# Reordered matmul issue in the chunked GLA step, and a shorter first half of the closing normalisation

A Trainium2 kernel in Tile, reviewed for correctness before it was run.

## The reference

~~~python
import jax, jax.numpy as jnp
from jax import lax
import numpy as np
D_MODEL = 1024
BATCH = 1
SEQ = 512
DEPTH = 2
GLA_HEADS = 4
GLA_DK = 64
GLA_DV = 128
GLA_GATE_RANK = 16
GLA_GATE_TAU = 16.0
GLA_CHUNK = 64
DSA_HEADS = 8
DSA_HD = 64
IDX_HEADS = 4
IDX_HD = 64
TOPK_MAX = 256
Q_BLOCK = 128
ROPE_THETA = 500000.0
ROPE_FRAC_DIV = 4
SGU_CHUNK = 128
SGU_GROUPS = 8
SGU_WIDTH = D_MODEL
D_FF = 2816
CONV_W = 3
EPS = 1e-6
LN_EPS = 1e-5
A_WIDTH = GLA_HEADS * GLA_DV
B_WIDTH = DSA_HEADS * DSA_HD
IN_WIDTHS = (
    GLA_HEADS * GLA_DK,
    GLA_HEADS * GLA_DK,
    GLA_HEADS * GLA_DV,
    A_WIDTH,
    GLA_GATE_RANK,
    DSA_HEADS * DSA_HD,
    DSA_HD,
    DSA_HD,
    IDX_HEADS * IDX_HD,
    IDX_HD,
    IDX_HEADS,
)
IN_WIDTH = sum(IN_WIDTHS)
N_EVEN = (DEPTH + 1) // 2
N_ODD = DEPTH // 2
kernel_name = "hybrid_gla_dsa_sgu_convffn"
def rmsnorm(x, g):
    xf = x.astype(jnp.float32)
    y = xf * lax.rsqrt(jnp.mean(xf * xf, axis=-1, keepdims=True) + EPS)
    return (y * g.astype(jnp.float32)).astype(x.dtype)
def layernorm(x, g, b):
    xf = x.astype(jnp.float32)
    mu = jnp.mean(xf, axis=-1, keepdims=True)
    xc = xf - mu
    y = xc * lax.rsqrt(jnp.mean(xc * xc, axis=-1, keepdims=True) + LN_EPS)
    return (y * g.astype(jnp.float32) + b.astype(jnp.float32)).astype(x.dtype)
def split_cols(a, widths):
    out, start = [], 0
    for w in widths:
        out.append(a[..., start:start + w])
        start += w
    return out
def rope_partial(x, pos):
    d = x.shape[-1]
    rd = d // ROPE_FRAC_DIV
    half = rd // 2
    inv = jnp.power(ROPE_THETA, -(jnp.arange(half, dtype=jnp.float32) * 2.0 / rd))
    ang = pos[:, None] * inv[None, :]
    cos = jnp.cos(ang)[:, None, :].astype(x.dtype)
    sin = jnp.sin(ang)[:, None, :].astype(x.dtype)
    x1, x2, rest = x[..., :half], x[..., half:rd], x[..., rd:]
    return jnp.concatenate([x1 * cos - x2 * sin, x2 * cos + x1 * sin, rest], axis=-1)
def gla_chunked(q, k, v, log_a):
    Bn, T, H, dk = q.shape
    dv = v.shape[-1]
    C = GLA_CHUNK
    N = T // C
    def chunks(a):
        return a.astype(jnp.float32).reshape(Bn, N, C, H, a.shape[-1]).transpose(0, 3, 1, 2, 4)
    qf = chunks(q) * (dk ** -0.5)
    kf, vf, la = chunks(k), chunks(v), chunks(log_a)
    b = jnp.cumsum(la, axis=3)
    b_last = b[:, :, :, -1:]
    b_mid = b[:, :, :, C // 2:C // 2 + 1]
    att = jnp.einsum('bhnid,bhnjd->bhnij', qf * jnp.exp(b - b_mid), kf * jnp.exp(b_mid - b))
    att = att * jnp.tril(jnp.ones((C, C), jnp.float32))
    o_intra = jnp.einsum('bhnij,bhnjd->bhnid', att, vf)
    dS = jnp.einsum('bhncd,bhnce->bhnde', kf * jnp.exp(b_last - b), vf)
    decay = jnp.exp(b_last[:, :, :, 0])
    def step(S, inp):
        dec, ds = inp
        return dec[..., None] * S + ds, S
    S0 = jnp.zeros((Bn, H, dk, dv), jnp.float32)
    _, S_prev = lax.scan(step, S0, (jnp.moveaxis(decay, 2, 0), jnp.moveaxis(dS, 2, 0)))
    S_prev = jnp.moveaxis(S_prev, 0, 2)
    o_inter = jnp.einsum('bhncd,bhnde->bhnce', qf * jnp.exp(b), S_prev)
    o = o_intra + o_inter
    return o.transpose(0, 2, 3, 1, 4).reshape(Bn, T, H, dv)
def dsa_attention(q, k, v, iq, ik, iw, topk):
    Bn, T, Hq, d = q.shape
    di = ik.shape[-1]
    NB = T // Q_BLOCK
    key_pos = jnp.arange(T, dtype=jnp.int32)
    ikf = ik.astype(jnp.float32)
    def to_blocks(a):
        return jnp.moveaxis(a.reshape((Bn, NB, Q_BLOCK) + a.shape[2:]), 1, 0)
    q_pos = key_pos.reshape(NB, Q_BLOCK)
    def one_block(args):
        qb, iqb, iwb, qp = args
        s_idx = jnp.einsum('bqhd,bsd->bqhs', iqb.astype(jnp.float32), ikf) * (di ** -0.5)
        score = jnp.einsum('bqh,bqhs->bqs', iwb.astype(jnp.float32), jax.nn.relu(s_idx))
        causal = key_pos[None, :] <= qp[:, None]
        score = jnp.where(causal[None], score, -jnp.inf)
        _, idx = lax.top_k(score, topk)
        kg = jax.vmap(lambda kb, ib: kb[ib])(k, idx)
        vg = jax.vmap(lambda vb, ib: vb[ib])(v, idx)
        valid = idx <= qp[None, :, None]
        s = jnp.einsum('bqhd,bqkd->bqhk', qb.astype(jnp.float32), kg.astype(jnp.float32)) * (d ** -0.5)
        s = jnp.where(valid[:, :, None, :], s, -jnp.inf)
        p = jax.nn.softmax(s, axis=-1)
        o = jnp.einsum('bqhk,bqkd->bqhd', p, vg.astype(jnp.float32))
        return o.astype(q.dtype)
    ob = lax.map(one_block, (to_blocks(q), to_blocks(iq), to_blocks(iw), q_pos))
    return jnp.moveaxis(ob, 0, 1).reshape(Bn, T, Hq * d)
def hybrid_attn_layer(x, g, w_in, w_a2, b_a, head_g, w_o, topk):
    Bn, T, _ = x.shape
    pos = jnp.arange(T, dtype=jnp.float32)
    h = rmsnorm(x, g)
    proj = h @ w_in
    aq, ak, av, ar, alr, bq, bk, bv, iq, ik, iw = split_cols(proj, IN_WIDTHS)
    log_a = jax.nn.log_sigmoid((alr @ w_a2 + b_a).astype(jnp.float32)) / GLA_GATE_TAU
    oa = gla_chunked(aq.reshape(Bn, T, GLA_HEADS, GLA_DK),
                     ak.reshape(Bn, T, GLA_HEADS, GLA_DK),
                     av.reshape(Bn, T, GLA_HEADS, GLA_DV),
                     log_a.reshape(Bn, T, GLA_HEADS, GLA_DK))
    oa = rmsnorm(oa, head_g).reshape(Bn, T, A_WIDTH).astype(x.dtype) * jax.nn.silu(ar)
    bq = rope_partial(bq.reshape(Bn, T, DSA_HEADS, DSA_HD), pos)
    bk = rope_partial(bk[:, :, None, :], pos)[:, :, 0, :]
    iq = rope_partial(iq.reshape(Bn, T, IDX_HEADS, IDX_HD), pos)
    ik = rope_partial(ik[:, :, None, :], pos)[:, :, 0, :]
    iw = iw * (IDX_HEADS ** -0.5)
    ob = dsa_attention(bq, bk, bv, iq, ik, iw, topk)
    return x + jnp.concatenate([oa, ob], axis=-1) @ w_o
def sgu_layer(x, g, w_uv, ln_g, ln_b, w_s, b_s, w_out):
    Bn, T, _ = x.shape
    NC = T // SGU_CHUNK
    gw = SGU_WIDTH // SGU_GROUPS
    h = rmsnorm(x, g)
    z = jax.nn.gelu(h @ w_uv)
    u, v = z[..., :SGU_WIDTH], z[..., SGU_WIDTH:]
    v = layernorm(v, ln_g, ln_b)
    vc = v.reshape(Bn, NC, SGU_CHUNK, SGU_GROUPS, gw)
    ws = w_s * jnp.tril(jnp.ones((SGU_CHUNK, SGU_CHUNK), w_s.dtype))
    mixed = jnp.einsum('gts,bnsgc->bntgc', ws, vc) + b_s.T[None, None, :, :, None]
    return x + (u * mixed.reshape(Bn, T, SGU_WIDTH)) @ w_out
def conv_ffn(x, g, w_up, conv_w, conv_b, w_down):
    T = x.shape[1]
    h = rmsnorm(x, g)
    a = h @ w_up
    ap = jnp.pad(a, ((0, 0), (CONV_W - 1, 0), (0, 0)))
    c = conv_b + sum(conv_w[j] * ap[:, j:j + T] for j in range(CONV_W))
    gate, up = c[..., :D_FF], c[..., D_FF:]
    return x + (jax.nn.silu(gate) * up) @ w_down
def setup_inputs(seed: int = 0) -> dict:
    key = jax.random.key(seed)
    ks = jax.random.split(key, 24)
    def nrm(k, shape, scale):
        return jax.random.normal(k, shape, jnp.float32) * scale
    D = D_MODEL
    return {
        "x": nrm(ks[0], (BATCH, SEQ, D), 1.0),
        "attn_norm": 1.0 + nrm(ks[1], (N_EVEN, D), 0.02),
        "attn_w_in": nrm(ks[2], (N_EVEN, D, IN_WIDTH), D ** -0.5),
        "gla_w_a2": nrm(ks[3], (N_EVEN, GLA_GATE_RANK, GLA_HEADS * GLA_DK), GLA_GATE_RANK ** -0.5),
        "gla_b_a": nrm(ks[4], (N_EVEN, GLA_HEADS * GLA_DK), 0.1),
        "gla_head_g": 1.0 + nrm(ks[5], (N_EVEN, GLA_DV), 0.02),
        "attn_w_o": nrm(ks[6], (N_EVEN, A_WIDTH + B_WIDTH, D), (A_WIDTH + B_WIDTH) ** -0.5),
        "sgu_norm": 1.0 + nrm(ks[7], (N_ODD, D), 0.02),
        "sgu_w_uv": nrm(ks[8], (N_ODD, D, 2 * SGU_WIDTH), D ** -0.5),
        "sgu_ln_g": 1.0 + nrm(ks[9], (N_ODD, SGU_WIDTH), 0.02),
        "sgu_ln_b": nrm(ks[10], (N_ODD, SGU_WIDTH), 0.02),
        "sgu_w_s": nrm(ks[11], (N_ODD, SGU_GROUPS, SGU_CHUNK, SGU_CHUNK), 0.5 * SGU_CHUNK ** -0.5),
        "sgu_b_s": 1.0 + nrm(ks[12], (N_ODD, SGU_GROUPS, SGU_CHUNK), 0.02),
        "sgu_w_out": nrm(ks[13], (N_ODD, SGU_WIDTH, D), SGU_WIDTH ** -0.5),
        "ffn_norm": 1.0 + nrm(ks[14], (DEPTH, D), 0.02),
        "ffn_w_up": nrm(ks[15], (DEPTH, D, 2 * D_FF), D ** -0.5),
        "ffn_conv_w": nrm(ks[16], (DEPTH, CONV_W, 2 * D_FF), CONV_W ** -0.5),
        "ffn_conv_b": nrm(ks[17], (DEPTH, 2 * D_FF), 0.02),
        "ffn_w_down": nrm(ks[18], (DEPTH, D_FF, D), D_FF ** -0.5),
        "final_norm": 1.0 + nrm(ks[19], (D,), 0.02),
    }
def reference(x, attn_norm, attn_w_in, gla_w_a2, gla_b_a, gla_head_g, attn_w_o,
              sgu_norm, sgu_w_uv, sgu_ln_g, sgu_ln_b, sgu_w_s, sgu_b_s, sgu_w_out,
              ffn_norm, ffn_w_up, ffn_conv_w, ffn_conv_b, ffn_w_down, final_norm):
    T = x.shape[1]
    topk = min(TOPK_MAX, T // 4)
    for i in range(DEPTH):
        j = i // 2
        if i % 2 == 0:
            x = hybrid_attn_layer(x, attn_norm[j], attn_w_in[j], gla_w_a2[j], gla_b_a[j],
                                  gla_head_g[j], attn_w_o[j], topk)
        else:
            x = sgu_layer(x, sgu_norm[j], sgu_w_uv[j], sgu_ln_g[j], sgu_ln_b[j],
                          sgu_w_s[j], sgu_b_s[j], sgu_w_out[j])
        x = conv_ffn(x, ffn_norm[i], ffn_w_up[i], ffn_conv_w[i], ffn_conv_b[i], ffn_w_down[i])
    return rmsnorm(x, final_norm)
_first_inputs = setup_inputs
def setup_inputs(seed=0):
    import zlib
    import numpy as np
    out = dict(_first_inputs(seed))
    spreads = {}
    factors = {'gla_b_a': 2.747,
     'gla_head_g': 5.005,
     'sgu_norm': 4.976,
     'sgu_ln_g': 8.0,
     'sgu_ln_b': 8.0,
     'sgu_b_s': 5.988,
     'ffn_norm': 2.937,
     'ffn_conv_b': 3.072,
     'final_norm': 2.831}
    for name, (base, spread) in spreads.items():
        noise = np.random.default_rng([zlib.crc32(name.encode()), seed]).standard_normal(out[name].shape)
        drawn = base * np.exp(spread * noise) if base else spread * noise
        out[name] = __import__('jax').numpy.asarray(drawn.astype(out[name].dtype))
    for name, factor in factors.items():
        out[name] = (out[name] * factor).astype(out[name].dtype)
    return out
_narrow_inputs = setup_inputs
def setup_inputs(seed=0):
    out = dict(_narrow_inputs(seed))
    wider = {'sgu_ln_g': 7.82, 'sgu_ln_b': 8.25, 'sgu_b_s': 3.82, 'final_norm': 3.2}
    for name, times in wider.items():
        mean = out[name].mean()
        out[name] = (mean + times * (out[name] - mean)).astype(out[name].dtype)
    return out
_drawn_inputs = setup_inputs
def setup_inputs(seed=0):
    import zlib
    import numpy as np
    out = dict(_drawn_inputs(seed))
    spreads = {}
    factors = {}
    for name, (base, spread) in spreads.items():
        noise = np.random.default_rng([zlib.crc32(name.encode()), seed]).standard_normal(out[name].shape)
        drawn = base * np.exp(spread * noise) if base else spread * noise
        out[name] = __import__('jax').numpy.asarray(drawn.astype(out[name].dtype))
    for name, factor in factors.items():
        out[name] = (out[name] * factor).astype(out[name].dtype)
    return out
~~~

## The kernel before

This version passed the check below.

~~~python
from contextlib import ExitStack, nullcontext
import concourse.bass as bass
import concourse.tile as tile
from concourse import mybir
from concourse._compat import with_exitstack
F32 = mybir.dt.float32
F32R = mybir.dt.float32r
BF16 = mybir.dt.bfloat16
AF = mybir.ActivationFunctionType
ALU = mybir.AluOpType
PSUM = bass.MemoryType.PSUM
P = 128
T = 512
NB = T // P
D = 1024
KD = D // P
DFF = 2816
NJ = DFF // P
TOPK = 128
EPS = 1e-6
LN_EPS = 1e-5
NEG = -1.0e30
TAKEN = -3.0e38
LOOKAHEAD = 2
ADDED = {
    "w_in_10", "w_in_11", "w_in_13", "w_in_14", "w_in_15", "w_in_16", "w_in_18", "w_in_6",
    "w_in_7", "w_o_0", "w_o_2", "w_o_3", "w_o_6", "w_o_7", "w_up0_0",
}
WARM = 20
ORDER = ("QK0 SC1 T1 QK2 LG BQ2 SC3 SC2 QK1 T1 DC0 QK3 T23 T2 T2 T3 AV DC1 ST1 BQ0 ST0 "
         "GL0 GL2 BQ1 BQ3 GL1 GL3 T1 W0 T2 T3 T1 T3 AR GT2 GT0 GT1 GT3 W2 W1 A2 A0 A1 W3 "
         "A3")
MIX_LAG = 4
SPREAD = 3
ON_ACT = {
    "av0", "av2", "av3", "on00", "on01", "on11", "on20", "on21", "pT001", "pT111",
    "pT200", "pT201", "pT210", "pT211", "pT220", "pT301", "pT311", "pT330", "pT331",
}
ON_POOL = {
    "ka0", "ka1", "qa0", "qa1", "rabq3", "rmbq0", "rmbq1", "rmiq0", "rsbq0", "rsbq1",
    "rsbq2", "rsbq3", "rsiq0", "rskk", "w_in_17", "w_in_19", "w_in_5", "w_in_8", "w_o_1",
    "w_o_4",
}
SWAPPED = {
    "nm00", "nm01", "nm02", "nm04", "nm14", "nm16", "nm20", "nm22", "nm24", "nm25",
    "nm30", "nm31", "nm33", "nm34",
}
@with_exitstack
def trunk(ctx: ExitStack, tc: tile.TileContext, I, out):
    nc = tc.nc
    V, S, G, PE = nc.vector, nc.scalar, nc.gpsimd, nc.tensor
    cst = ctx.enter_context(tc.tile_pool(name="cst", bufs=1))
    xpool = ctx.enter_context(tc.tile_pool(name="xpool", bufs=KD))
    wpool = ctx.enter_context(tc.tile_pool(name="wpool", bufs=3))
    bpool = ctx.enter_context(tc.tile_pool(name="bpool", bufs=11))
    spool = ctx.enter_context(tc.tile_pool(name="spool", bufs=15))
    tpool = ctx.enter_context(tc.tile_pool(name="tpool", bufs=2))
    pacc = ctx.enter_context(tc.tile_pool(name="pacc", bufs=4, space=PSUM))
    paux = ctx.enter_context(tc.tile_pool(name="paux", bufs=4, space=PSUM))
    def together(i, other):
        tc.add_manual_dep(i.ins, other.ins.name,
                          mybir.DependencyInfo(mybir.DependencyClass.Sync, mybir.DependencyReason.DATA),
                          reason="together")
    def slot(name, dt=F32):
        return spool.tile([P, T], dt, tag="s", name=name)
    def big(name, shape, dt=F32):
        return bpool.tile(shape, dt, tag="b", name=name)
    def small(name, n, bufs=4):
        return tpool.tile([P, n], F32, tag=f"t{n}", name=name, bufs=bufs)
    def acc(name):
        return pacc.tile([P, T], F32, tag="acc", name=name)
    def aux(name):
        return paux.tile([P, T], F32, tag="aux", name=name)
    pg = cst.tile([P, 40], F32, name="pg")
    nc.scalar.dma_start(pg, I["gains"])
    pv = cst.tile([P, I["pv"].shape[1]], F32, name="pv")
    x = [xpool.tile([P, T], F32, tag="x", name=f"x{d}") for d in range(KD)]
    con = cst.tile([P, 3, P], F32, name="con")
    ident, cmask, gmask = con[:, 0, :], con[:, 1, :], con[:, 2, :]
    def eng(name):
        return G if name in ON_POOL else V
    def gain(i, d):
        return pg[:, 8 * i + d:8 * i + d + 1]
    def conv_w(l, m, j):
        o = (l * 44 + m) * 3 + j
        return pv[:, o:o + 1]
    def conv_b(l, m):
        o = 264 + l * 44 + m
        return pv[:, o:o + 1]
    def gate_b(i):
        o = 264 + 88 + i
        return pv[:, o:o + 1]
    CS = [slot("rope_c"), slot("rope_s")]
    one = cst.tile([P, 1], F32, name="one")
    V.memset(one, 1.0)
    warm = slot("warm", BF16)
    V.memset(warm, 0.0)
    first = small("first", 4)
    S.activation(first[:, :1], one, AF.Square)
    pw = aux("ps_warm")
    for _ in range(WARM):
        PE.matmul(pw, warm[:, :P], warm, start=True, stop=True)
    mhalf = cst.tile([P, 4], F32, name="mhalf")
    V.memset(mhalf, -0.5)
    order = []
    for name, n in (("w_in", 20), ("w_o", 8), ("w_up0", 44), ("w_dn0", 24), ("w_uv", 16),
                    ("w_out", 8), ("w_up1", 44), ("w_dn1", 24)):
        for c in range(n):
            cols = 768 if name.startswith("w_dn") and c % 3 == 2 else 1024
            if name.startswith("w_dn"):
                src = I["w_dn"][int(name[4]), c // 3][:, 1024 * (c % 3):1024 * (c % 3) + cols]
            elif name.startswith("w_up"):
                src = I["w_up"][int(name[4]), c]
            else:
                src = I[name][c]
            order.append((f"{name}_{c}", src, cols))
    at = {"QK1": [5], "QK2": [6], "QK3": [7], "BQ0": [8], "BQ1": [9], "BQ2": [10], "BQ3": [11],
          "AV": [12, 13, 14, 15], "AR": [16, 17, 18, 19]}
    order[5:20] = [order[i] for name in ORDER.split() for i in at.get(name, ())]
    ready = {}
    state = {"made": 0, "used": 0}
    def make_chunk():
        i = state["made"]
        state["made"] += 1
        name, src, cols = order[i]
        raw = wpool.tile([P, 1024], F32, tag="raw", name="raw_" + name, bufs=2)
        h = wpool.tile([P, 1024], F32R, tag="wh", name="h_" + name, bufs=3)
        l = wpool.tile([P, 1024], F32R, tag="wl", name="l_" + name, bufs=3)
        if i < 4:
            for k2 in range(2):
                w = slice(k2 * T, (k2 + 1) * T)
                nc.sync.dma_start(x[2 * i + k2], I["xT"][2 * i + k2])
                nc.sync.dma_start(raw[:, w], src[:, w])
                S.copy(h[:, w], raw[:, w])
                V.tensor_sub(l[:, w], raw[:, w], h[:, w])
            if i == 2:
                for t, src in ((con, I["con"]), (CS[0], I["rope"][0]), (CS[1], I["rope"][1]), (pv, I["pv"])):
                    nc.sync.dma_start(t, src)
        else:
            nc.sync.dma_start(raw[:, :cols], src)
            S.copy(h[:, :cols], raw[:, :cols])
            if name in ADDED:
                S.activation(l[:, :cols], h[:, :cols].bitcast(F32), AF.Copy, scale=-1.0)
                nc.gpsimd.dma_start(l[:, :cols], src, accum_op=ALU.add)
            else:
                eng(name).tensor_sub(l[:, :cols], raw[:, :cols], h[:, :cols])
        ready[i] = (h, l)
    def chunk():
        i = state["used"]
        state["used"] += 1
        while state["made"] < min(i + 1 + LOOKAHEAD, len(order)):
            make_chunk()
        return ready.pop(i)
    def mm3(ps, wh, wl, xh, xl, start, stop):
        PE.matmul(ps, wh, xh, start=start, stop=False)
        PE.matmul(ps, wh, xl, start=False, stop=False)
        PE.matmul(ps, wl, xh, start=False, stop=stop)
    class Normed:
        pass
    def prep(n, d, gi):
        xh = xpool.tile([P, T], F32R, tag="xh", name=f"xh{gi}_{d}")
        xl = xpool.tile([P, T], F32R, tag="xl", name=f"xl{gi}_{d}")
        if gi:
            square(n, d, eng(f"ss{gi}"))
        S.activation(xh, x[d], AF.Identity, scale=gain(gi, d))
        V.scalar_tensor_tensor(xl, x[d], gain(gi, d), xh.bitcast(F32), op0=ALU.mult,
                               op1=ALU.subtract)
        n.h.append(xh)
        n.l.append(xl)
        if not gi:
            square(n, d, V)
    def square(n, d, E):
        q = slot(f"sq{d}")
        S.activation(q, x[d], AF.Square)
        if d == 0:
            n.ss = q
        elif d < KD - 1:
            E.tensor_add(n.ss, n.ss, q)
        else:
            n.last = q
    def residual(d, ps, step):
        with tc.high_priority() if d == KD - 1 else nullcontext():
            V.tensor_add(x[d], x[d], ps)
            step(d)
    def normed():
        n = Normed()
        n.h, n.l, n.stage, n.last = [], [], 0, None
        return n
    def stats(n):
        n.stage = 1
        if n.last is not None:
            V.tensor_add(n.ss, n.ss, n.last)
        ps = aux("ps_ss")
        for b in range(NB):
            t = slice(b * P, (b + 1) * P)
            PE.matmul(ps[:, b:b + 1], n.ss[:, t], one, start=True, stop=True)
        ms = small("ms", 4)
        V.tensor_scalar(ms, ps[:, :4], 1.0 / D, EPS, op0=ALU.mult, op1=ALU.add)
        n.r = small("rcol", 4)
        G.tensor_tensor(n.r, ms, mhalf, op=ALU.pow)
    def spread(n):
        n.stage = 2
        pr = aux("ps_r")
        for b in range(NB):
            PE.transpose(pr[:, b * P:(b + 1) * P], n.r[:, b:b + 1].to_broadcast([P, P]), ident)
        n.R = xpool.tile([P, T], F32, tag="R", name="R", bufs=2)
        S.copy(n.R, pr)
    def chan(n, name):
        wh, wl = chunk()
        ps = acc(name)
        for k in range(KD):
            c = slice(k * P, (k + 1) * P)
            mm3(ps, wh[:, c], wl[:, c], n.h[k], n.l[k], k == 0, k == KD - 1)
            if k == SPREAD and n.stage == 1:
                spread(n)
        if n.stage == 0:
            stats(n)
        return ps
    def tokens(n, name):
        ps = [acc(f"{name}{b}") for b in range(NB)]
        for c in range(4):
            wh, wl = chunk()
            for b in range(NB):
                t = slice(b * P, (b + 1) * P)
                for k2 in range(2):
                    k = 2 * c + k2
                    w = slice(k2 * T, (k2 + 1) * T)
                    PE.matmul(ps[b], n.h[k][:, t], wh[:, w], start=k == 0, stop=False)
                    PE.matmul(ps[b], n.l[k][:, t], wh[:, w], start=False, stop=False)
                    PE.matmul(ps[b], n.h[k][:, t], wl[:, w], start=False, stop=k == KD - 1)
            if n.stage == 0:
                stats(n)
        return ps
    n0 = normed()
    ps = [(acc if j < 2 else aux)(f"p_first{j}") for j in range(4)]
    for c in range(4):
        wh, wl = chunk()
        for k2 in range(2):
            k = 2 * c + k2
            prep(n0, k, 0)
            for j in range(4):
                w = slice(k2 * T + j * P, k2 * T + (j + 1) * P)
                mm3(ps[j], wh[:, w], wl[:, w], n0.h[k], n0.l[k], k == 0, k == KD - 1)
    stats(n0)
    swap = [i ^ 8 if i < 16 else i for i in range(32)]
    lo, hi = slice(0, 64), slice(64, P)
    def halves(ps, cs, name):
        t1 = slot("rope1")
        sw = slot("rope2")
        t = slot("rope3")
        V.tensor_mul(t1, ps, cs[0])
        V.stream_shuffle(out=sw, in_=ps, mask=swap)
        eng("rm" + name).tensor_mul(sw, sw, cs[1])
        eng("ra" + name).tensor_add(t, t1, sw)
        h = slot("rope4", F32R)
        l = slot("rope5", F32R)
        S.copy(h, t)
        eng("rs" + name).tensor_sub(l, t, h)
        return h, l
    def queries(ps, cs, dst, name):
        h, l = halves(ps, cs, name)
        for e, rows in enumerate((lo, hi)):
            nc.sync.dma_start(dst[e][lo].bitcast(F32), h[rows].bitcast(F32))
            nc.sync.dma_start(dst[e][hi].bitcast(F32), l[rows].bitcast(F32))
    def dots(ps, q, ks):
        PE.matmul(ps, q, ks[0], start=True, stop=False)
        PE.matmul(ps, q, ks[1], start=False, stop=True)
    iq = big("iq", [P, 4, T], F32R)
    for i in range(2):
        queries(ps[1 + i], CS, (iq[:, 2 * i, :], iq[:, 2 * i + 1, :]), f"iq{i}")
    qk = big("qk", [P, 4, T])
    ps_aq = chan(n0, "p_aq0")
    RCS = [slot("rope_rc"), slot("rope_rs")]
    for i in range(2):
        eng(f"rcs{i}").tensor_mul(RCS[i], CS[i], n0.R)
    h, l = halves(ps[0], RCS, "kk")
    keys = [[slot(f"key{e}{i}", F32R) for i in range(2)] for e in range(2)]
    for e, rows in enumerate((lo, hi)):
        for part, dst in zip((h, l), keys[e]):
            nc.sync.dma_start(dst[lo].bitcast(F32), part[rows].bitcast(F32))
            nc.sync.dma_start(dst[hi].bitcast(F32), part[rows].bitcast(F32))
    misc = slot("misc")
    V.tensor_mul(misc[:112], ps[3][:112], n0.R[:112])
    pt = aux("pt_misc")
    for b in range(NB):
        PE.transpose(pt[:, b * 112:(b + 1) * 112], misc[:112, b * P:(b + 1) * P], ident[:112, :112])
    tok = slot("tok")
    S.copy(tok[:, :448], pt[:, :448])
    tok = tok[:, :448].rearrange("p (b c) -> p b c", c=112)
    iw = small("iw", 16, 1)
    iw = iw.rearrange("p (b h) -> p b h", h=4)
    V.tensor_scalar(iw, tok[:, :, 64:68], 1.0 / 16.0, None, op0=ALU.mult)
    mask = {0: cmask}
    def scores(b):
        n = P * (b + 1)
        t = slice(b * P, (b + 1) * P)
        sc = slot(f"score{b}")
        mask[b] = sc[:, :n]
        for h in range(4):
            ps = aux(f"ps_idx{b}{h}")
            dots(ps[:, :n], iq[:, h, t], [k[:, :n] for k in keys[0]])
            r = slot("idxr")
            S.activation(r[:, :n], ps[:, :n], AF.Relu, scale=n0.r[:, b:b + 1])
            if h == 0:
                V.tensor_scalar(sc[:, :n], r[:, :n], iw[:, b, 0:1], None, op0=ALU.mult)
            else:
                V.scalar_tensor_tensor(sc[:, :n], r[:, :n], iw[:, b, h:h + 1], sc[:, :n],
                                       op0=ALU.mult, op1=ALU.add)
        V.tensor_add(sc[:, t], sc[:, t], cmask)
    def topk(blocks, rounds):
        for r in range(rounds):
            for b in blocks:
                m8 = tpool.tile([P, 8], F32, tag="m8", name="m8", bufs=3)
                V.max(m8, mask[b])
                V.match_replace(out=mask[b], in_to_replace=m8, in_values=mask[b], imm_value=TAKEN)
                picked[b] += 1
                if picked[b] == TOPK // 8:
                    V.tensor_scalar(mask[b], mask[b], 0.5 * TAKEN, NEG, op0=ALU.is_gt, op1=ALU.mult)
    def queries_keys(i):
        ps = ps_aq if i == 0 else chan(n0, f"p_qk{i}")
        if i < 2:
            V.scalar_tensor_tensor(qk[:, i, :], ps, 0.125, n0.R, op0=ALU.mult, op1=ALU.mult)
        else:
            V.tensor_mul(qk[:, i, :], ps, n0.R)
    hg = pv[:, 354:355]
    wa2 = cst.tile([P, 2 * P], F32, name="wa2")
    nc.scalar.dma_start(wa2[96:112, :], I["wa2"])
    dec = small("dec", 16, 1).rearrange("p (i n) -> p i n", n=8)
    B = {}
    def lazy(name, shape, dt=F32):
        if name not in B:
            B[name] = big(name, shape, dt)
        return B[name]
    def logits():
        bcum = lazy("bcum", [P, 4, T])
        smask = slot("smask")
        G.memset(smask, 1.0)
        G.memset(smask.rearrange("p (n c) -> p n c", c=64)[:, :, 0:1], 0.0)
        zs, es = [], []
        for i in range(2):
            ps = aux(f"ps_z{i}")
            PE.matmul(ps, wa2[96:112, i * P:(i + 1) * P], misc[96:112, :], start=True, stop=True)
            zs.append(slot(f"z{i}"))
            es.append(slot(f"ez{i}"))
            S.activation(zs[i], ps, AF.Identity, bias=gate_b(i))
            S.activation(es[i], ps, AF.Abs, bias=gate_b(i))
        for e in es:
            S.activation(e, e, AF.Exp, scale=-1.0)
        for e in es:
            S.activation(e, e, AF.Ln, bias=1.0)
        for i in range(2):
            V.scalar_tensor_tensor(zs[i], zs[i], 0.0, es[i], op0=ALU.min, op1=ALU.subtract)
            V.tensor_tensor_scan(bcum[:, i, :], smask, zs[i], 0.0, ALU.mult, ALU.add)
    def decays(i):
        bcum, qa, ka = B["bcum"], lazy("qa", [P, 2, T]), lazy("ka", [P, 2, T])
        bv = bcum[:, i, :].rearrange("p (n c) -> p n c", c=64)
        bm = slot("bm")
        eng(f"bm{i}").tensor_tensor(bm.rearrange("p (n c) -> p n c", c=64), bv,
                                    bv[:, :, 32:33].to_broadcast([P, 8, 64]), op=ALU.subtract)
        bmv = bm.rearrange("p (n c) -> p n c", c=64)
        S.activation(ka[:, i, :], bm, AF.Exp, scale=-1.0 / 16)
        S.activation(qa[:, i, :], bm, AF.Exp, scale=1.0 / 16)
        V.tensor_add(dec[:, i, :7], bmv[:, :7, 63], bv[:, 1:, 32])
        S.activation(dec[:, i, :7], dec[:, i, :7], AF.Exp, scale=1.0 / 16)
        for name, a, s in (("ka", ka, 2), ("qa", qa, 0)):
            eng(f"{name}{i}").tensor_mul(a[:, i, :], a[:, i, :], qk[:, s + i, :])
    def values():
        av = lazy("av", [P, NB, T])
        ps = tokens(n0, "p_av")
        for b in range(NB):
            if f"av{b}" in ON_ACT:
                S.activation(av[:, b, :], ps[b], AF.Copy, scale=n0.r[:, b:b + 1])
            else:
                V.tensor_scalar(av[:, b, :], ps[b], n0.r[:, b:b + 1], None, op0=ALU.mult)
    def states(i):
        kt, av, Sall = lazy("kt", [P, 2, NB, P]), B["av"], lazy("Sall", [P, 2, 8, P])
        ps = aux(f"ps_kt{i}")
        for b in range(NB):
            PE.transpose(ps[:, b * P:(b + 1) * P], B["ka"][:, i, b * P:(b + 1) * P], ident)
        S.copy(kt[:, i].rearrange("p b c -> p (b c)"), ps)
        ds = [aux(f"ps_ds{i}{c}") for c in range(2)]
        for n in range(7):
            b, c = divmod(n, 2)
            for hh in range(2):
                PE.matmul(ds[c][64 * hh:64 * hh + 64, b * P:(b + 1) * P],
                          kt[64 * c:64 * c + 64, i, b, 64 * hh:64 * hh + 64],
                          av[64 * c:64 * c + 64, b, (2 * i + hh) * P:(2 * i + hh + 1) * P],
                          start=True, stop=True)
        for n in range(7):
            b, c = divmod(n, 2)
            src = ds[c][:, b * P:(b + 1) * P]
            own = slot(f"own{n % 2}")[:, :P]
            if n == 0:
                V.tensor_copy(own, src)
            else:
                V.tensor_add(own, Sall[:, i, n, :], src)
            S.activation(Sall[:, i, n + 1, :], own, AF.Copy, scale=dec[:, i, n:n + 1])
    def split(h, l, ps):
        S.copy(h, ps)
        V.tensor_sub(l, ps, h)
    def gla(b):
        qa, ka, av, Sall, on = B["qa"], B["ka"], B["av"], B["Sall"], lazy("on", [P, NB, T])
        t = slice(b * P, (b + 1) * P)
        at = slot("at").rearrange("p (e i c) -> p e i c", e=2, c=P)
        for e in range(2):
            hp = slice(64 * e, 64 * e + 64)
            ps = aux(f"ps_at{b}{e}")
            for i in range(2):
                PE.matmul(ps[:, i * P:(i + 1) * P], ka[hp, i, t], qa[hp, i, t], start=True, stop=True)
            V.tensor_mul(at[:, e], ps[:, :2 * P].rearrange("p (i c) -> p i c", c=P),
                         gmask[:, None, :].to_broadcast([P, 2, P]))
        ss = small("oss", 4)
        os = []
        for e in range(2):
            hp = slice(64 * e, 64 * e + 64)
            ps = aux(f"ps_o{b}{e}")
            os.append(ps)
            for i in range(2):
                h = 2 * i + e
                cols = slice(i * P, (i + 1) * P)
                PE.matmul(ps[:, cols], at[:, e, i, :], av[:, b, h * P:(h + 1) * P], start=True,
                          stop=False, skip_group_check=True)
                for c in range(2):
                    n = 2 * b + c
                    if n:
                        PE.matmul(ps[64 * c:64 * c + 64, cols], qa[hp, i, n * 64:(n + 1) * 64],
                                  Sall[hp, i, n, :], start=False, stop=True, skip_group_check=True)
            for i in range(2):
                h = 2 * i + e
                junk = slot("junk")
                S.activation(junk[:, :P], ps[:, i * P:(i + 1) * P], AF.Square, accum_out=ss[:, h:h + 1])
        V.tensor_scalar(ss, ss, 1.0 / P, EPS, op0=ALU.mult, op1=ALU.add)
        rs = small("ors", 4)
        G.tensor_tensor(rs, ss, mhalf, op=ALU.pow)
        for h in range(4):
            i, e = divmod(h, 2)
            o = on[:, b, h * P:(h + 1) * P]
            if f"on{b}{h}" in ON_ACT:
                S.activation(o, os[e][:, i * P:(i + 1) * P], AF.Copy, scale=rs[:, h:h + 1])
            else:
                V.tensor_scalar(o, os[e][:, i * P:(i + 1) * P], rs[:, h:h + 1], None, op0=ALU.mult)
    def gates():
        sr = lazy("sr", [P, NB, T])
        ps = tokens(n0, "p_ar")
        for b in range(NB):
            S.activation(sr[:, b, :], ps[b], AF.Silu, scale=n0.r[:, b:b + 1])
    def gate(b):
        t = slice(b * P, (b + 1) * P)
        oa = slot("oa")
        eng(f"gate{b}").tensor_mul(oa, B["on"][:, b, :], B["sr"][:, b, :])
        pt = aux(f"pt_oa{b}")
        for h in range(4):
            PE.transpose(pt[:, h * P:(h + 1) * P], oa[:, h * P:(h + 1) * P], ident)
        ah, al = lazy("ah", [P, 4, T], F32R)[:, :, t], lazy("al", [P, 4, T], F32R)[:, :, t]
        pt = pt.rearrange("p (h c) -> p h c", c=P)
        S.activation(ah, pt, AF.Copy, scale=hg)
        V.scalar_tensor_tensor(al, pt, hg, ah.bitcast(F32), op0=ALU.mult, op1=ALU.subtract)
    def heads(i):
        bq = lazy(f"bq{i // 2}", [P, 4, T], F32R)
        queries(chan(n0, f"p_bq{i}"), RCS, [bq[:, 2 * (i % 2) + e, :] for e in range(2)], f"bq{i}")
    prob = {}
    def weigh(b):
        n = P * (b + 1)
        t = slice(b * P, (b + 1) * P)
        prob[b] = pr = [(big(f"pr{b}{e}", [P, 4, T]) if b else
                         slot(f"pr{b}{e}").rearrange("p (j t) -> p j t", t=P)) for e in range(2)]
        mx = small("mx", 8)
        sm = small("sm", 8)
        for h in (0, 2, 4, 6, 1, 3, 5, 7):
            p = pr[h % 2][:, h // 2, :n]
            ps = aux(f"ps_qk{b}{h}")
            dots(ps[:, :n], B[f"bq{h // 4}"][:, h % 4, t], [k[:, :n] for k in keys[1]])
            V.tensor_tensor_reduce(out=p, in0=ps[:, :n], in1=mask[b], op0=ALU.add, op1=ALU.min,
                                   scale=-0.125, scalar=3.0e38, accum_out=mx[:, h:h + 1])
            S.activation(p, p, AF.Exp, bias=mx[:, h:h + 1], scale=-1.0, accum_out=sm[:, h:h + 1])
            V.reciprocal(sm[:, h:h + 1], sm[:, h:h + 1])
            if (h % 2) != (f"nm{b}{h}" in SWAPPED):
                V.tensor_scalar(p, p, sm[:, h:h + 1], None, op0=ALU.mult)
            else:
                S.activation(p, p, AF.Copy, scale=sm[:, h:h + 1])
    def gather(b):
        t = slice(b * P, (b + 1) * P)
        pr = prob.pop(b)
        po = aux(f"po{b}")
        for st in range(b + 1):
            pT = []
            for e in range(2):
                pt = aux(f"pt_p{b}{st}{e}")
                for j in range(4):
                    PE.transpose(pt[:, j * P:(j + 1) * P], pr[e][:, j, st * P:(st + 1) * P], ident)
                pT.append(slot("pT"))
                if f"pT{b}{st}{e}" in ON_ACT:
                    pT[e] = (pT[e], S.copy(pT[e], pt))
                else:
                    pT[e] = (pT[e], V.tensor_copy(pT[e], pt))
            for e in range(2):
                i = PE.matmul(po[64 * e:64 * e + 64, :], tok[:, st, 0:64], pT[e][0], start=st == 0,
                              stop=st == b)
                if e == 0:
                    together(i, pT[1][1])
        split(lazy("bh", [P, 4, T], F32R)[:, :, t], lazy("bl", [P, 4, T], F32R)[:, :, t],
              po.rearrange("p (j c) -> p j c", c=P))
    picked = [0] * NB
    steps = {"QK": queries_keys, "SC": scores, "LG": logits, "DC": decays, "BQ": heads, "AV": values,
             "ST": states, "GL": gla, "AR": gates, "GT": gate, "W": weigh, "A": gather}
    for name in ORDER.split():
        step = name.rstrip("0123")
        i = name[len(step):]
        if step == "T":
            topk([int(b) for b in i], 4)
        elif i:
            steps[step](int(i))
        else:
            steps[step]()
    def out_half(h, l, last, n):
        for c in range(4):
            wh, wl = chunk()
            for d2 in range(2):
                d = 2 * c + d2
                ps = acc(f"p_o{d}")
                for k in range(4):
                    w = slice((4 * d2 + k) * P, (4 * d2 + k + 1) * P)
                    mm3(ps, wh[:, w], wl[:, w], h[:, k, :], l[:, k, :], k == 0, k == 3)
                if last:
                    residual(d, ps, lambda d: prep(n, d, 2))
                else:
                    V.tensor_add(x[d], x[d], ps)
    out_half(B["ah"], B["al"], False, None)
    n1 = normed()
    out_half(B["bh"], B["bl"], True, n1)
    def ffn(l, n, nxt, gi):
        g = [big(f"g{l}_{i}", [P, 4, T], F32R) for i in range(NJ // 2)]
        for j in range(NJ):
            c = []
            both = [chan(n, f"p_up{l}_{half * NJ + j}") for half in range(2)]
            for half in range(2):
                m = half * NJ + j
                ps = both[half]
                a = slot("a")
                V.tensor_mul(a, ps, n.R)
                cc = slot("c")
                S.activation(cc, a, AF.Identity, bias=conv_b(l, m), scale=conv_w(l, m, 2))
                V.scalar_tensor_tensor(cc[:, 1:], a[:, :T - 1], conv_w(l, m, 1), cc[:, 1:],
                                       op0=ALU.mult, op1=ALU.add)
                V.scalar_tensor_tensor(cc[:, 2:], a[:, :T - 2], conv_w(l, m, 0), cc[:, 2:],
                                       op0=ALU.mult, op1=ALU.add)
                c.append(cc)
            S.activation(c[0], c[0], AF.Silu)
            V.tensor_mul(c[1], c[0], c[1])
            gh = g[j // 2][:, 2 * (j % 2), :]
            gl = g[j // 2][:, 2 * (j % 2) + 1, :]
            S.copy(gh, c[1])
            V.tensor_sub(gl, c[1], gh)
        for d in range(KD):
            w3 = []
            def down(ps, t):
                for j in range(NJ):
                    if len(w3) == j // 8:
                        w3.append(chunk())
                    wh, wl = w3[j // 8]
                    w = slice(j % 8 * P, (j % 8 + 1) * P)
                    mm3(ps, wh[:, w], wl[:, w], g[j // 2][:, 2 * (j % 2), t],
                        g[j // 2][:, 2 * (j % 2) + 1, t], j == 0, j == NJ - 1)
            def step(d):
                if gi == 4:
                    square(nxt, d, V)
                    S.mul(x[d], x[d], gain(4, d))
                else:
                    prep(nxt, d, gi)
            if gi == 4 and d == KD - 1:
                for half in range(2):
                    t = slice(half * 256, half * 256 + 256)
                    ps = acc(f"p_dn{l}_{d}{half}")
                    down(ps[:, :256], t)
                    close(nxt, ps[:, :256], t)
            else:
                ps = acc(f"p_dn{l}_{d}")
                down(ps, slice(0, T))
                residual(d, ps, step)
    def close(n, ps, t):
        with tc.high_priority():
            xd = x[KD - 1][:, t]
            V.tensor_add(xd, xd, ps)
            q = slot("sq")[:, :256]
            S.activation(q, xd, AF.Square)
            S.mul(xd, xd, gain(4, KD - 1))
            pq = aux("ps_sq")
            ss = n.ss[:, t]
            for b in range(2):
                c = slice(b * P, (b + 1) * P)
                PE.matmul(pq[:, b:b + 1], ss[:, c], one, start=True, stop=False)
                PE.matmul(pq[:, b:b + 1], q[:, c], one, start=False, stop=True)
            ms = small("ms", 4)
            V.tensor_scalar(ms[:, :2], pq[:, :2], 1.0 / D, EPS, op0=ALU.mult, op1=ALU.add)
            r = small("rcol", 4)
            G.tensor_tensor(r[:, :2], ms[:, :2], mhalf[:, :2], op=ALU.pow)
            prs = []
            for name in ("ps_rr", "ps_rc"):
                pr = aux(name)[:, :256]
                for b in range(2):
                    PE.transpose(pr[:, b * P:(b + 1) * P], r[:, b:b + 1].to_broadcast([P, P]), ident)
                prs.append(pr)
            pr = prs[0]
            R = slot("R")[:, :256]
            S.copy(R, prs[1])
            for d in range(0, KD, 2):
                y = slot("y").rearrange("p (a t) -> p a t", a=2)
                V.tensor_mul(y[:, 0], x[d][:, t], pr)
                if d >= 4:
                    G.tensor_mul(y[:, 1], x[d + 1][:, t], R)
                else:
                    V.tensor_mul(y[:, 1], x[d + 1][:, t], pr)
                nc.sync.dma_start(out[d:d + 2, :, t].rearrange("a p t -> p a t"), y)
    n2 = normed()
    ffn(0, n1, n2, 1)
    v = [big(f"v{b}", [P, 2, T]) for b in range(NB)]
    for hh in range(2):
        ps = tokens(n2, f"p_v{hh}")
        for b in range(NB):
            S.activation(v[b][:, hh, :], ps[b], AF.Gelu_apprx_tanh, scale=n2.r[:, b:b + 1])
    lng = big("lng", [P, D])
    nc.scalar.dma_start(lng, I["ln_g"].to_broadcast([P, D]))
    lnb = big("lnb", [P, D])
    nc.scalar.dma_start(lnb, I["ln_b"].to_broadcast([P, D]))
    for b in range(NB):
        st = small("bst", 12, 2).rearrange("p (a s) -> p a s", s=6)
        for hh in range(2):
            V.bn_stats(st[:, hh, :], v[b][:, hh, :])
        mv = small("mv", 2)
        V.bn_aggr(mv, st)
        V.tensor_scalar(mv[:, 1:2], mv[:, 1:2], LN_EPS, None, op0=ALU.add)
        G.tensor_tensor(mv[:, 1:2], mv[:, 1:2], mhalf[:, :1], op=ALU.pow)
        vb = v[b].rearrange("p a t -> p (a t)")
        V.tensor_scalar(vb, vb, mv[:, 0:1], mv[:, 1:2], op0=ALU.subtract, op1=ALU.mult)
        V.tensor_mul(vb, vb, lng)
        V.tensor_add(vb, vb, lnb)
    ws = big("ws", [P, 8, P])
    nc.scalar.dma_start(ws, I["w_s"])
    tri = cst.tile([P, P], F32, name="tri")
    nc.scalar.dma_start(tri, I["tri"])
    V.tensor_mul(ws, ws, tri[:, None, :].to_broadcast([P, 8, P]))
    bs = big("bs", [P, 8, P])
    nc.scalar.dma_start(bs.rearrange("p g t -> p (g t)"), I["b_s"].to_broadcast([P, 8 * P]))
    uh, ul, us = [], [], {}
    def mix(g):
        pm = aux(f"pm{g}")
        for b in range(NB):
            PE.matmul(pm[:, b * P:(b + 1) * P], v[b].rearrange("p a t -> p (a t)")[:, g * P:(g + 1) * P],
                      ws[:, g, :], start=True, stop=True)
        m = slot("m")
        V.tensor_add(m.rearrange("p (b t) -> p b t", t=P), pm.rearrange("p (b t) -> p b t", t=P),
                     bs[:, g:g + 1, :].to_broadcast([P, NB, P]))
        u = us.pop(g)
        V.tensor_mul(u, u, m)
        if g % 4 == 0:
            uh.append(big(f"uh{g}", [P, 4, T], F32R))
            ul.append(big(f"ul{g}", [P, 4, T], F32R))
        S.copy(uh[-1][:, g % 4, :], u)
        V.tensor_sub(ul[-1][:, g % 4, :], u, uh[-1][:, g % 4, :])
    for g in range(8):
        ps = chan(n2, f"p_u{g}")
        us[g] = slot("u")
        V.tensor_mul(us[g], ps, n2.R)
        S.activation(us[g], us[g], AF.Gelu_apprx_tanh)
        if g >= MIX_LAG:
            mix(g - MIX_LAG)
    for g in range(8 - MIX_LAG, 8):
        mix(g)
    n3 = normed()
    for d in range(KD):
        wh, wl = chunk()
        ps = acc(f"p_so{d}")
        for k in range(8):
            w = slice(k * P, (k + 1) * P)
            mm3(ps, wh[:, w], wl[:, w], uh[k // 4][:, k % 4, :], ul[k // 4][:, k % 4, :], k == 0, k == 7)
        residual(d, ps, lambda d: prep(n3, d, 3))
    ffn(1, n3, normed(), 4)
def _layout(inp):
    import numpy as np
    f = {k: np.asarray(v) for k, v in inp.items()}
    A = {}
    A["xT"] = f["x"][0].T.reshape(KD, P, T)
    def by_k(w):
        return w.reshape(w.shape[0] // P, P, w.shape[1]).transpose(1, 0, 2)
    w = f["attn_w_in"][0]
    pad = lambda n: np.zeros((D, n), w.dtype)
    ik, iq, iw = w[:, 2448:2512], w[:, 2192:2448], w[:, 2512:2516]
    bk, bv, bq = w[:, 2064:2128], w[:, 2128:2192], w[:, 1552:2064]
    alr = w[:, 1536:1552]
    cm = lambda m: [by_k(m[:, i:i + P]).reshape(P, 1024) for i in range(0, m.shape[1], P)]
    tm = lambda m: [by_k(m)[:, 2 * c:2 * c + 2].reshape(P, 1024) for c in range(4)]
    first = np.concatenate([ik, bk, iq, bv, iw, pad(28), alr, pad(16)], axis=1)
    A["w_in"] = np.stack(tm(first) + cm(w[:, 0:512]) + cm(bq) + tm(w[:, 512:1024]) + tm(w[:, 1024:1536]))
    w = f["attn_w_o"][0]
    A["w_o"] = np.stack([
        w[512 * h:512 * (h + 1), 256 * c:256 * (c + 1)].reshape(4, P, 2, P).transpose(1, 2, 0, 3).reshape(P, 1024)
        for h in range(2) for c in range(4)])
    w = f["ffn_w_up"]
    idx = [h * NJ + j for j in range(NJ) for h in range(2)]
    A["w_up"] = w.reshape(2, KD, P, 2 * NJ, P).transpose(0, 3, 2, 1, 4)[:, idx].reshape(2, 2 * NJ, P, 1024)
    w = f["ffn_w_down"]
    A["w_dn"] = w.reshape(2, NJ, P, KD, P).transpose(0, 3, 2, 1, 4).reshape(2, KD, P, NJ * P)
    w = f["sgu_w_uv"][0]
    A["w_uv"] = np.stack(tm(w[:, 1024:1536]) + tm(w[:, 1536:2048])
                         + [by_k(w[:, i * P:(i + 1) * P]).reshape(P, 1024) for i in range(8)])
    w = f["sgu_w_out"][0]
    A["w_out"] = np.stack([by_k(w[:, i * P:(i + 1) * P]).reshape(P, 1024) for i in range(8)])
    gains = [f["attn_norm"][0], f["sgu_norm"][0], f["ffn_norm"][0], f["ffn_norm"][1], f["final_norm"]]
    A["gains"] = np.concatenate([g.reshape(KD, P).T for g in gains], axis=1)
    A["pv"] = np.concatenate(
        [f["ffn_conv_w"].reshape(2, 3, 44, P).transpose(3, 0, 2, 1).reshape(P, 264),
           f["ffn_conv_b"].reshape(2, 44, P).transpose(2, 0, 1).reshape(P, 88),
           f["gla_b_a"][0].reshape(2, P).T, f["gla_head_g"][0].reshape(P, 1)], axis=1)
    A["wa2"] = f["gla_w_a2"][0]
    A["ln_g"] = f["sgu_ln_g"]
    A["ln_b"] = f["sgu_ln_b"]
    A["b_s"] = f["sgu_b_s"][0].reshape(1, 1024)
    A["w_s"] = f["sgu_w_s"][0].transpose(2, 0, 1)
    i = np.arange(P)
    le = i[:, None] <= i[None, :]
    A["con"] = np.stack([np.eye(P, dtype=np.float32),
                         np.where(le.T, 0.0, NEG).astype(np.float32),
                         (le & (i[:, None] // 64 == i[None, :] // 64)).astype(np.float32)], axis=1)
    A["tri"] = le.astype(np.float32)
    half = 8
    inv = np.power(np.float32(500000.0), -(np.arange(half, dtype=np.float32) * np.float32(2.0) / np.float32(16)))
    ang = np.arange(T, dtype=np.float32)[None, :] * inv.astype(np.float32)[:, None]
    c, s = np.cos(ang).astype(np.float32), np.sin(ang).astype(np.float32)
    rope = np.zeros((2, 64, T), np.float32)
    rope[0] = 1.0
    rope[0, :8] = rope[0, 8:16] = c
    rope[1, :8], rope[1, 8:16] = -s, s
    A["rope"] = np.concatenate([rope, rope], axis=1)
    return {k: np.ascontiguousarray(v) for k, v in A.items()}
def kernel(**inputs):
    import numpy as _np
    import concourse.bacc as _bacc
    import concourse.tile as _tile
    from concourse.bass_utils import run_bass_kernel_spmd as _run
    nc = _bacc.Bacc("TRN2", target_bir_lowering=False, num_devices=1)
    arrays, args = {}, {}
    for name, a in _layout(inputs).items():
        arrays[f"in_{name}"] = a
        args[name] = nc.dram_tensor(f"in_{name}", a.shape, mybir.dt.from_np(a.dtype), kind="ExternalInput").ap()
    out = nc.dram_tensor("out_0", (KD, P, T), F32, kind="ExternalOutput").ap()
    with _tile.TileContext(nc) as tc:
        trunk(tc, args, out)
    r = _run(nc, [arrays], core_ids=[0])
    return _np.ascontiguousarray(r.results[0]["out_0"].reshape(D, T).T)[None]
~~~

## The change

The GLA step now issues its K=64 matmuls in alternating row halves, each half writing its own PSUM tile, so that neighbouring small matmuls can overlap in the PE array. All within-chunk products are issued first, then the inter-chunk products that accumulate onto them, then the squares for the head norm. In the closing normalisation, the first half of the tokens folds its last square into the running sum on the Vector engine. It then needs one matmul per block and one broadcast tile, while the second half keeps the lower-latency form.

~~~diff
--- before.py
+++ after.py
@@ -401,35 +401,33 @@
     def gla(b):
         qa, ka, av, Sall, on = B["qa"], B["ka"], B["av"], B["Sall"], lazy("on", [P, NB, T])
         t = slice(b * P, (b + 1) * P)
         at = slot("at").rearrange("p (e i c) -> p e i c", e=2, c=P)
+        rows = [slice(64 * e, 64 * e + 64) for e in range(2)]
+        cols = [slice(i * P, (i + 1) * P) for i in range(2)]
+        heads = [(i, e) for i in range(2) for e in range(2)]
+        ps = [aux(f"ps_at{b}{e}") for e in range(2)]
+        for i, e in heads:
+            PE.matmul(ps[e][:, cols[i]], ka[rows[e], i, t], qa[rows[e], i, t], start=True, stop=True)
         for e in range(2):
-            hp = slice(64 * e, 64 * e + 64)
-            ps = aux(f"ps_at{b}{e}")
-            for i in range(2):
-                PE.matmul(ps[:, i * P:(i + 1) * P], ka[hp, i, t], qa[hp, i, t], start=True, stop=True)
-            V.tensor_mul(at[:, e], ps[:, :2 * P].rearrange("p (i c) -> p i c", c=P),
+            V.tensor_mul(at[:, e], ps[e][:, :2 * P].rearrange("p (i c) -> p i c", c=P),
                          gmask[:, None, :].to_broadcast([P, 2, P]))
         ss = small("oss", 4)
-        os = []
-        for e in range(2):
-            hp = slice(64 * e, 64 * e + 64)
-            ps = aux(f"ps_o{b}{e}")
-            os.append(ps)
-            for i in range(2):
-                h = 2 * i + e
-                cols = slice(i * P, (i + 1) * P)
-                PE.matmul(ps[:, cols], at[:, e, i, :], av[:, b, h * P:(h + 1) * P], start=True,
-                          stop=False, skip_group_check=True)
-                for c in range(2):
-                    n = 2 * b + c
-                    if n:
-                        PE.matmul(ps[64 * c:64 * c + 64, cols], qa[hp, i, n * 64:(n + 1) * 64],
-                                  Sall[hp, i, n, :], start=False, stop=True, skip_group_check=True)
-            for i in range(2):
-                h = 2 * i + e
-                junk = slot("junk")
-                S.activation(junk[:, :P], ps[:, i * P:(i + 1) * P], AF.Square, accum_out=ss[:, h:h + 1])
+        os = [aux(f"ps_o{b}{e}") for e in range(2)]
+        for i, e in sorted(heads, key=lambda h: h[1]):
+            h = 2 * i + e
+            PE.matmul(os[e][:, cols[i]], at[:, e, i, :], av[:, b, h * P:(h + 1) * P], start=True,
+                      stop=False, skip_group_check=True)
+        for i, e in heads:
+            for c in range(2):
+                n = 2 * b + c
+                if n:
+                    PE.matmul(os[e][rows[c], cols[i]], qa[rows[e], i, n * 64:(n + 1) * 64],
+                              Sall[rows[e], i, n, :], start=False, stop=True, skip_group_check=True)
+        for i, e in heads:
+            h = 2 * i + e
+            junk = slot("junk")
+            S.activation(junk[:, :P], os[e][:, cols[i]], AF.Square, accum_out=ss[:, h:h + 1])
         V.tensor_scalar(ss, ss, 1.0 / P, EPS, op0=ALU.mult, op1=ALU.add)
         rs = small("ors", 4)
         G.tensor_tensor(rs, ss, mhalf, op=ALU.pow)
         for h in range(4):
@@ -571,39 +569,42 @@
                 for half in range(2):
                     t = slice(half * 256, half * 256 + 256)
                     ps = acc(f"p_dn{l}_{d}{half}")
                     down(ps[:, :256], t)
-                    close(nxt, ps[:, :256], t)
+                    close(nxt, ps[:, :256], t, half == 1)
             else:
                 ps = acc(f"p_dn{l}_{d}")
                 down(ps, slice(0, T))
                 residual(d, ps, step)
-    def close(n, ps, t):
+    def close(n, ps, t, last):
         with tc.high_priority():
             xd = x[KD - 1][:, t]
             V.tensor_add(xd, xd, ps)
             q = slot("sq")[:, :256]
             S.activation(q, xd, AF.Square)
             S.mul(xd, xd, gain(4, KD - 1))
             pq = aux("ps_sq")
             ss = n.ss[:, t]
+            if not last:
+                V.tensor_add(q, q, ss)
             for b in range(2):
                 c = slice(b * P, (b + 1) * P)
-                PE.matmul(pq[:, b:b + 1], ss[:, c], one, start=True, stop=False)
-                PE.matmul(pq[:, b:b + 1], q[:, c], one, start=False, stop=True)
+                if last:
+                    PE.matmul(pq[:, b:b + 1], ss[:, c], one, start=True, stop=False)
+                PE.matmul(pq[:, b:b + 1], q[:, c], one, start=not last, stop=True)
             ms = small("ms", 4)
             V.tensor_scalar(ms[:, :2], pq[:, :2], 1.0 / D, EPS, op0=ALU.mult, op1=ALU.add)
             r = small("rcol", 4)
             G.tensor_tensor(r[:, :2], ms[:, :2], mhalf[:, :2], op=ALU.pow)
             prs = []
-            for name in ("ps_rr", "ps_rc"):
+            for name in ("ps_rr", "ps_rc") if last else ("ps_rr",):
                 pr = aux(name)[:, :256]
                 for b in range(2):
                     PE.transpose(pr[:, b * P:(b + 1) * P], r[:, b:b + 1].to_broadcast([P, P]), ident)
                 prs.append(pr)
             pr = prs[0]
             R = slot("R")[:, :256]
-            S.copy(R, prs[1])
+            S.copy(R, prs[-1])
             for d in range(0, KD, 2):
                 y = slot("y").rearrange("p (a t) -> p a t", a=2)
                 V.tensor_mul(y[:, 0], x[d][:, t], pr)
                 if d >= 4:
~~~

## The check

The check is the build for the chip, then a run in the instruction-level simulator with its race detector on. The run must end, and the outputs must be finite and agree with the reference within bounds. The ways it can end:

A. it passes
B. a data race: two accesses to the same memory (SBUF, PSUM or DRAM) that nothing orders, a PSUM bank conflict among them
C. a semaphore race: a wait that different increments can meet, or an increment or clear that is not ordered with a wait and can change what the wait sees
D. deadlock or hang: instructions wait on each other for ever, whether the build finds the cycle, the simulator stops, or the run times out
E. NaN or inf turns up in an output or on the way
F. wrong values: finite, but they differ from the reference by more than the check allows
G. a read of memory that was never written or still holds another tile's data, or an access out of bounds
H. the build refuses the kernel: no space, an operand or instruction that the hardware rules do not allow, or a check of the builder such as low-precision accumulation
I. the chip stops the program with an error

## The review, before the run

**Accumulation in `os[e]` (highest risk).** Each `os[e]` is one aux tile `[P, 512]` fp32, which is exactly one 2 KiB bank. It holds two heads: i=0 in columns 0–127 and i=1 in columns 128–255.

The old order opened `cols` for i=0, ran its inter matmuls onto it, and only then issued `start=True` for i=1. The new code runs `for i, e in sorted(heads, key=lambda h: h[1])`, that is (0,0), (1,0), (0,1), (1,1), all with `start=True`. Only afterwards do the `start=False` matmuls run.

The Trainium skill's PSUM page says a starting matmul clears the written-bits of the whole 2 KiB bank in every quadrant it writes, not just its own columns. It leaves the data in place. Tracing bank `os[0]`:

1. Intra (0,0), M=128: clears the bank in all four quadrants, writes columns 0–127 and sets their bits.
2. Intra (1,0), M=128: clears the bank again, including the bits of columns 0–127, then sets only columns 128–255.
3. Inter (0,0), `os[0][rows[c], cols[0]]`, `start=False`: the bits are clear, so it overwrites the intra product.
4. Inter (1,0) into `cols[1]`: the bits are set, so it accumulates correctly.

`os[1]` behaves the same. Heads h = 2i+e with i=0, so heads 0 and 1, lose `o_intra` in every chunk with n ≥ 1: 7 of 8 chunks, or 448 of 512 tokens. Only n=0 survives, because `if n:` skips it. Heads 2 and 3 are right.

Nothing is unwritten or non-finite, and `skip_group_check=True` silences the group check. Tile orders the accesses but does not repair the flags.

The damage is large. The head RMS norm rescales the remaining `o_inter` to unit size, `gla_head_g` is about 5, and two of the four GLA heads feed `w_o`. The error reaches the residual stream at a size comparable to `x`.

**`ps_at` tiles.** Each matmul is its own start/stop group and nothing accumulates, so the second start's clear is harmless. Row half e writes only bank `ps[e]`, so different row tiles do not share a bank. Safe.

**Row tiles in the inter matmuls.** `rows[e]` goes only to `os[e]`; c selects separate output quadrants from the same row tile. No bank collision between row tiles.

**Aux slots.** First writes follow allocation order: ps_at0, ps_at1, ps_o0, ps_o1. That is four tiles for `bufs=4`, and the ps_at tiles are released by their `tensor_mul`. No slot cycle.

**Names.** The local `heads`, `rows` and `cols` shadow only inside `gla`. The `steps` table still holds the outer function `heads`. The comprehension and lambda variables do not leak.

**Squares.** `accum_out=ss[:, h:h + 1]` fills all four columns, only in a different order. Safe.

**`close`, first half.** `n.ss` is complete after d=6. `V.tensor_add(q, q, ss)` works on two `[P, 256]` fp32 views, and the single matmul has `start=not last`, so True, with `stop=True`. Correct.

**`close`, second half.** The `ss` matmul starts and the `q` matmul adds. Column 0 is finished before column 1's start clears the bank. Correct.

**`prs[-1]`.** With one broadcast tile, Scalar's copy and Vector's multiplies read the same bank, and Tile serialises same-bank pairs. `gla` already read `os[e]` from both engines (`on00` on Scalar, `on02` on Vector) in the passing version. Safe.

**Least trust:** the two `start=True` matmuls into one `os[e]` bank ahead of the accumulating loop. The remaining doubt is whether the simulator clears bits over the whole bank rather than over the written columns. Nothing in the earlier passing code exercised that case across columns; `gather` interleaves groups only across quadrants.

Chances: A 10%, B 2%, C 1%, D 1%, E 1%, F 82%, G 1%, H 2%, I 0%.

Forecast: F.

## The result

The version gave wrong values.

~~~text
output 0 (1, 512, 1024): relative error 8.263e-01 (under 2e-2 is asked for); farthest at (0, 240, 169): 5.105767726898193 for -7.71301794052124
~~~

## The repair

A later version passed the same check. Against the failing version:

~~~diff
--- before.py
+++ after.py
@@ -415,7 +415,7 @@
         os = [aux(f"ps_o{b}{e}") for e in range(2)]
         for i, e in sorted(heads, key=lambda h: h[1]):
             h = 2 * i + e
-            PE.matmul(os[e][:, cols[i]], at[:, e, i, :], av[:, b, h * P:(h + 1) * P], start=True,
+            PE.matmul(os[e][:, cols[i]], at[:, e, i, :], av[:, b, h * P:(h + 1) * P], start=i == 0,
                       stop=False, skip_group_check=True)
         for i, e in heads:
             for c in range(2):
~~~

## Why

**The fault.** Each `os[e]` is one `[P, T]` fp32 aux tile, 512 × 4 = 2048 bytes per partition, so one PSUM bank. It holds two accumulation groups, head i=0 in columns 0–127 and head i=1 in columns 128–255. The changed code opens both groups before it adds to either:

`for i, e in sorted(heads, key=lambda h: h[1]):` … `start=True,` `stop=False, skip_group_check=True)`

The sort is stable, so the order is (0,0), (1,0), (0,1), (1,1). In each bank the i=0 product comes first and the i=1 product second, both with `start=True`.

A starting matmul clears the written-bits of the whole bank over the quadrants it writes, and leaves the data. In one bank, the events are:

1. Intra i=0 covers 128 partitions, so all four quadrants. It clears the bank, writes columns 0–127 and sets their bits.
2. Intra i=1 clears the bank again, then sets only the bits of columns 128–255. The data of columns 0–127 is intact but its bits are clear.
3. The inter matmuls, `start=False`, reach `cols[0]`. The bits are clear, so they overwrite the intra product instead of adding to it.
4. The inter matmuls on `cols[1]` find the bits set and add.

Since `h = 2 * i + e`, the damaged heads are 0 and 1. The inter matmul is skipped only for n = 0 (`if n:`), so 7 of 8 chunks, 448 of 512 tokens, keep `o_inter` without `o_intra`. The values are finite and every byte read was written, so the fault shows up only in the comparison: relative error 8.263e-01. The farthest element is at token 240, which is in chunk 240 // 64 = 3, inside the damaged range.

**Why the version before passed.** It ran start, then all the inter matmuls for i=0 (one in block 0, where n = 0 is skipped, two in the others), and only then `start=True` for i=1. That clear hit the bits of a group that needed no more additions.

**The repair.** Its single changed line is `start=i == 0`. The i=0 product still clears the bank and sets columns 0–127. The i=1 product now clears nothing. It finds the bits of columns 128–255 clear from the first matmul, overwrites there and sets them. Both column ranges are then set when the accumulating loop runs, so every inter product is added.

This is a cure: no check is relaxed, and `skip_group_check=True` was there before and stays. It depends on i=0 being the first matmul in each bank, which the issue order gives, with the sort or without it.

**What has nothing to do with it.** The reordered `ps_at` matmuls, the reordered squares and the changes to `close` all stand unchanged in the version that passed.

**Not settled.** The message does not split the error by head or token, so heads 0 and 1 and the 448 tokens come from the code and the written-bit rule, not from a printed comparison. The size 8.263e-01 is not derived here.

## On a chip

Yes. The Trainium skill's PSUM page reports, as measured on trn2, that a second starting matmul in the same bank and quadrant makes the first group's next non-starting matmul overwrite its partial sum, with no error raised. The chip would therefore return wrong numbers silently; no chip run is shown.

## The review in hindsight

The review found the fault and chose the right letter. The deciding step was tracing the written-bits of one bank through four events instead of reading the column slices as separate accumulators: "Intra (1,0), M=128: clears the bank again, including the bits of columns 0–127, then sets only columns 128–255." From there the overwrite by the inter matmuls followed, and so did the affected heads and chunks.

Expanding the sort key into the actual order, (0,0), (1,0), (0,1), (1,1), showed that i=1 starts second in each bank; that both starts precede every accumulation follows from the two loops being separate.

It left one doubt open, whether the simulator clears bits over the whole bank or only over the written columns. The failing run and the one-flag repair show that the clear reaches beyond the written columns, as the whole-bank rule says. It also cleared `ps_at`, the squares and `close`, and all of these are unchanged in the version that passed.

## What to carry to other kernels

When matmuls are regrouped so that several accumulation groups share a PSUM bank, list the start flags per bank and quadrant in issue order. A start clears the written-bits of the whole 2 KiB bank in the quadrants it writes, so disjoint columns do not protect a group that is still open there. Check that each group is finished before the next one starts, or that only the first matmul issued in each bank and quadrant starts, that it covers every quadrant the later groups write, and that those groups use disjoint columns, so that they overwrite through clear bits. A loop that passed because its groups ran one after another can break by reordering alone, with every address and operand unchanged.
